# A change to a kernel

A Trainium2 kernel in raw Bass. Each change is traced through the code before it is run; then its result is given, and at the end why.

## The inputs

From the reference program:

~~~python
D_MODEL = 1024
BATCH = 1
SEQ = 1024
DEPTH = 2
Q_BLOCK = 128
NEG_INF = -1e30
MLA_HEADS = 8
MLA_Q_LORA = 256
MLA_KV_LORA = 128
MLA_NOPE_DIM = 64
MLA_ROPE_DIM = 32
MLA_V_DIM = 64
MLA_QK_DIM = MLA_NOPE_DIM + MLA_ROPE_DIM
ROPE_THETA = 10000.0
CONV_CHANNELS = 512
CONV_WIDTH = 31
MIX0_IN = MLA_Q_LORA + MLA_KV_LORA + MLA_ROPE_DIM + 2 * CONV_CHANNELS
MIX0_OUT = MLA_HEADS * MLA_V_DIM + CONV_CHANNELS
NSA_HEADS = 16
NSA_KV_GROUPS = 2
NSA_HEADS_PER_GROUP = NSA_HEADS // NSA_KV_GROUPS
NSA_HEAD_DIM = 64
NSA_KV_WIDTH = NSA_KV_GROUPS * NSA_HEAD_DIM
NSA_IN = NSA_HEADS * NSA_HEAD_DIM + 6 * NSA_KV_WIDTH + 3 * NSA_HEADS
CMP_BLOCK = 32
CMP_STRIDE = 16
CMP_HIDDEN = 128
SLC_BLOCK = 64
SLC_TOP_N = 8
WINDOW = 256
FORCE_SCORE = 1e4
MOE_GROUPS = 4
MOE_EXPERTS_PER_GROUP = 8
MOE_EXPERTS = MOE_GROUPS * MOE_EXPERTS_PER_GROUP
MOE_TOP_K = 2
MOE_HIDDEN = 256
MOE_ROW_BLOCK = 128
kernel_name = "hybrid_mla_conformer_nsa_hmoe"
~~~

## The kernel

This version passes the check below. Parts that the changes do not touch are left out, as marked.

~~~python
from contextlib import ExitStack
import numpy as np
import concourse.bass as bass
from concourse import mybir
F32 = mybir.dt.float32
I32 = mybir.dt.int32
U32 = mybir.dt.uint32
ALU = mybir.AluOpType
ACT = mybir.ActivationFunctionType
X_AXIS = mybir.AxisListType.X
P = 128
SEQ = 1024
TILES = SEQ // P
TILE_ORDER = (0, 7, 1, 6, 2, 5, 3, 4)
D = 1024
CHUNKS = D // P
BANK = 512
# ... lines 18 to 34 left out
class Phase:
# ... lines 36 to 43 left out
    def sb(self, name, shape, dt=F32):
        return self.stack.enter_context(self.nc.sbuf_tensor(f"{self.name}_{name}", shape, dt))
    def ps(self, name, shape=(P, BANK)):
        return self.stack.enter_context(self.nc.psum_tensor(f"{self.name}_{name}", list(shape), F32))
    def sem(self, name):
        s = self.stack.enter_context(self.nc.semaphore(f"{self.name}_{name}"))
        Phase.numbers.append(s.num)
        return s
# ... lines 52 to 54 left out
    for first, last in zip([n for n in numbers if n - 1 not in numbers], ends):
# ... lines 56 to 60 left out
        self.eng, self.sem, self.n = eng, sem, 0
    def link(self, ins):
        self.n += 1
        ins.then_inc(self.sem, 1)
        self.eng.wait_ge(self.sem, self.n)
def over(ap, shape):
    return ap.broadcast_to(list(shape))
# ... lines 68 to 330 left out
def project_out(nc, name, layer, o_cols, w_view, x_rows, early_w, early_here, ident, logits, h_dram, x_kept, A, mask_room=None):
# ... lines 332 to 338 left out
    with Phase(nc, name) as ph:
# ... lines 340 to 354 left out
        w_here = (early_here, ph.sem("w_here"))
# ... lines 356 to 514 left out
def mla_inputs(nc, latents, lat_sum, q_cols, k_cols, v_rows, conv, gated, taps, conv_bias, conv_out_cols, ln_g, ln_b,
# ... lines 516 to 525 left out
    with Phase(nc, "mlain") as ph:
# ... lines 527 to 546 left out
        GROUPS = HEADS2 // 4
# ... lines 548 to 550 left out
        with nc.Block() as block:
            @block.gpsimd
            def _(pool):
# ... lines 554 to 557 left out
                for t in range(TILES):
                    if t >= 2:
                        pool.wait_ge(turned, GROUPS * (t - 1))
# ... lines 561 to 646 left out
            def _(act):
# ... lines 648 to 651 left out
                def copy_latent(t):
# ... lines 653 to 655 left out
                    act.activation(lat_cols[:, t % 2, :, :], lat_turn[:, 0:3 * P].rearrange("p (c n) -> p c n", c=3),
                                   ACT.Copy).then_inc(lat_copied, 1)
                def take(t):
                    act.wait_ge(up_done, 2 * t + 1)
                    if t >= 2:
                        act.wait_ge(turned, GROUPS * (t - 1))
                    act.activation(qk[:, t % 2, 0:MLA_HEADS, :], q_up[:, 0:UP].rearrange("p (h d) -> p h d", d=QK),
                                   ACT.Copy).then_inc(qk_copied, 1)
                    kv = kv_up[:, :].rearrange("p (h d) -> p h d", d=NOPE + V_DIM)
                    act.wait_ge(up_done, 2 * t + 2)
                    act.activation(qk[:, t % 2, MLA_HEADS:, 0:NOPE], kv[:, :, 0:NOPE], ACT.Copy).then_inc(qk_copied, 1)
                    act.activation(v_rows[:, t, :].rearrange("p (h d) -> p h d", d=V_DIM), kv[:, :, NOPE:],
                                   ACT.Copy).then_inc(qk_copied, 1)
# ... lines 669 to 673 left out
                def columns(t):
                    for g in range(GROUPS):
                        n = GROUPS * t + g
                        act.wait_ge(turned, n + 1)
                        act.activation(head_columns(n), turn[n % 2][0:QK, :].rearrange("p (h n) -> p h n", h=4),
                                       ACT.Copy).then_inc(out_act, 1)
# ... lines 680 to 700 left out
                act.wait_ge(own, 3)
# ... lines 702 to 726 left out
            def _(dve):
                def reduce(t):
# ... lines 729 to 732 left out
                    dve.tensor_reduce(ssum[:, b, :], sq[:, b], X_AXIS, ALU.add).then_inc(reduced, 1)
# ... lines 734 to 736 left out
                    dve.reciprocal(ssum[:, b, :], ssum[:, b, :]).then_inc(mean_ready, 1)
                def rotate(t):
# ... lines 739 to 742 left out
                    dve.tensor_tensor(rows, rows, over(rstd[:, b, :].unsqueeze(2), (P, HEADS2, QK)), ALU.mult).then_inc(scaled, 1)
# ... lines 744 to 773 left out
                def conv_variance(h):
# ... lines 775 to 777 left out
                    dve.reciprocal(conv_inv[:, part(h)], conv_inv[:, part(h)]).then_inc(conv_mean, 1)
# ... lines 779 to 782 left out
                dve.tensor_scalar(lat_sum[:, 0, :], lat_sum[:, 0, :], 1.0 / Q_LORA, RMS_EPS, ALU.mult, ALU.add).then_inc(own, 1)
                dve.tensor_scalar(lat_sum[:, 1, :], lat_sum[:, 1, :], 1.0 / KV_LORA, RMS_EPS, ALU.mult, ALU.add).then_inc(own, 1)
                dve.wait_ge(own, 2)
                dve.reciprocal(lat_sum[:, :, :], lat_sum[:, :, :]).then_inc(own, 1)
# ... lines 787 to 818 left out
def attend(nc, name, steps, ident, loads=None, prepare=None):
    S = len(steps)
# ... lines 821 to 836 left out
    def wide(s):
        return BR > 1 and steps[s]["branches"][0]["blocks"] * P > BANK
    with Phase(nc, name) as ph:
# ... lines 840 to 863 left out
        with nc.Block() as block:
# ... lines 865 to 869 left out
            def _(pe):
# ... lines 871 to 875 left out
                def score(s, r):
                    st, br = steps[s], steps[s]["branches"][r]
                    if s:
                        pe.wait_ge(masked, SUB * s if r or wide(s) or BR == 1 else SUB * (s - 1) + 2)
# ... lines 880 to 962 left out
            def _(dve):
# ... lines 964 to 980 left out
                def inverse(s, r):
                    dve.wait_ge(exp_done, SUB * s + 2 * (r + 1))
                    b, at = s % BUFS, slice(2 * r, 2 * r + 2)
                    dve.reciprocal(inv[:, b, at], total[:, b, at]).then_inc(inv_ready, 1)
# ... lines 985 to 1046 left out
GROUPS = 4
PER_GROUP = 8
EXPERTS = GROUPS * PER_GROUP
TOP_K = 2
# ... lines 1051 to 1056 stand in the diff
CAP = P // 2
MORE_BLOCKS = 18
MORE_GROUP = 6
BLOCKS = UNITS + MORE_BLOCKS
WEIGHT_BUFS = 6
# ... lines 1062 to 1072 stand in the diff
        return [unit]
    first = WIDE + 2 * (unit - WIDE)
    return [first, first + 1]
SEQUENCE = unit_sequence()
# ... lines 1077 to 1079 left out
PAIRS_BEFORE = [sum(len(p) == 2 for p in PLACES[:n]) for n in range(UNITS + 1)]
def pool_semaphores(nc, layer):
    counts = {"x": ROW_BUFS, "y": 1}
    return {k: [nc.alloc_semaphore(f"pool{layer}_{k}{i}") for i in range(n)] for k, n in counts.items()}
GATE, UP, DOWN = range(3)
def load_expert(eng, A, layer, e, w, here):
# ... lines 1086 to 1089 left out
def load_place(eng, A, layer, i, order, w, w_here):
    n, place = LOADS[i]
    e = eng.value_load(order[place:place + 1, 0:1], min_val=0, max_val=EXPERTS - 1)
    load_expert(eng, A, layer, e, w[i % WEIGHT_BUFS], w_here[i % WEIGHT_BUFS])
def load_router(nc, layer, w, bias, here, A):
    with nc.allow_non_contiguous_dma(reason="small weights, once"):
        nc.sync.dma_start(w[:, :, 0:GROUPS], A["moe_router_group"][layer].rearrange("(p c) n -> p c n", p=P)).then_inc(here, 16)
        nc.sync.dma_start(w[:, :, GROUPS:], A["moe_router_expert"][layer].rearrange("(p c) n -> p c n", p=P)).then_inc(here, 16)
    nc.sync.dma_start(bias[:, 0:GROUPS], A["moe_router_group_b"][layer].partition_broadcast(P)).then_inc(here, 16)
    nc.sync.dma_start(bias[:, GROUPS:], A["moe_router_expert_b"][layer].partition_broadcast(P)).then_inc(here, 16)
# ... lines 1100 to 1106 stand in the diff
        STEPS = SEQ // P
        ROUND = 1.5 * 2 ** 23
        HALF_TILES = T // 2
        HALF_NARROW = NARROW // 2
# ... lines 1111 to 1132 left out
        group_hot = ph.sb("group_hot", [P, T, G4])
        code = ph.sb("code", [P, 1 + TOP_K, T])
        picked = ph.sb("picked", [P, T, G4, E8])
        inner = ph.sb("inner", [P, T, E8])
        inner_top = ph.sb("inner_top", [P, TOP_K, T])
        hot = ph.sb("hot", [P, TOP_K, T, E8])
        chosen = ph.sb("chosen", [P, TOP_K, T, G4, E8])
        member = ph.sb("member", [P, EXPERTS, T])
        so_far = ph.sb("so_far", [P, EXPERTS, T])
        exceeds = ph.sb("exceeds", [P, EXPERTS, STEPS])
        extra = ph.sb("extra", [P, EXPERTS])
        later = ph.sb("later", [P, EXPERTS])
        beyond = ph.sb("beyond", [P, EXPERTS, T])
# ... lines 1146 to 1161 stand in the diff
            def _(sp):
                sp.wait_ge(order_ready, 1)
                loads(sp)
            @block.gpsimd
            def _(pool):
                def count_off(to, pattern, base, per_partition=0):
                    pool.iota(to, pattern=pattern, base=base, channel_multiplier=per_partition,
                              allow_small_or_imprecise_dtypes=True).then_inc(made, 1)
                count_off(rank_code[:, :], [[-1, E8]], E8)
                pool.memset(not_before[:, :], 0.0).then_inc(made, 1)
                pool.memset(carry[:, :, :], 1.0).then_inc(made, 1)
                count_off(token[:, :], [[P, T]], -SEQ, 1)
                for g in range(GROUPS):
                    first = g * PER_GROUP
                    count_off(tie[:, first:first + 1], [[1, 1]], 2 * (GROUPS - g) * SEQ * EXPERTS)
# ... lines 1177 to 1179 left out
                count_off(turn_no[:, :], [[1, MORE_BLOCKS]], 0)
                count_off(steps[:, :], [[P, STEPS]], 0)
                count_off(row_no[:, :], [[1, P]], 0)
                count_off(block_no[:, :], [[1, BLOCKS]], 0)
                count_off(no_token[:, :], [[1, 1]], SEQ, 1)
                pool.wait_ge(made, MADE)
                pool.memset(carry[:, :, 0], 0.0).then_inc(carry_made, 1)
                pool.affine_select(out=not_before[:, :], in_=not_before[:, :], compare_op=ALU.is_gt, fill=-1.0, base=0,
# ... lines 1188 to 1193 stand in the diff
                pe.wait_ge(exps_ready, 3)
                pe.wait_ge(carry_made, 2)
                pe.matmul(rank_ps[:, 0:T * EXPERTS], not_before[:, :], member[:, :, :].rearrange("p e t -> p (e t)"),
                          start=True, stop=False)
                pe.wait_ge(summed, 1)
                pe.matmul(total_ps[:, 0:EXPERTS], ones[:, :], so_far[:, :, T - 1], start=True, stop=True).then_inc(ranked, 1)
                pe.matmul(rank_ps[:, 0:T * EXPERTS], ones[:, :], so_far[:, :, :].rearrange("p e t -> p (e t)"),
                          start=False, stop=True).then_inc(ranked, 1)
# ... lines 1202 to 1219 stand in the diff
                def first_hot(to, values, top, codes, width, n):
                    mine.link(dve.tensor_reduce(top, values, X_AXIS, ALU.max))
                    mine.link(dve.tensor_tensor(to, values, over(top.unsqueeze(2), (P, T, width)), ALU.is_equal))
                    mine.link(dve.tensor_tensor(to, to, over(codes.unsqueeze(1), (P, T, width)), ALU.mult))
                    mine.link(dve.tensor_reduce(code[:, n, :], to, X_AXIS, ALU.max))
                    mine.link(dve.tensor_tensor(to, to, over(code[:, n, :].unsqueeze(2), (P, T, width)), ALU.is_equal))
                dve.wait_ge(made, 1)
                group = logits[:, :, 0:G4]
                first_hot(group_hot[:, :, :], group, group_top[:, :], rank_code[:, E8 - G4:], G4, 0)
                dve.tensor_tensor(parts[:, :, :], group, over(group_top[:, :].unsqueeze(2), (P, T, G4)),
                                  ALU.subtract).then_inc(exps_ready, 1)
                mine.link(dve.tensor_tensor(picked[:, :, :, :], logits[:, :, G4:].rearrange("p t (g e) -> p t g e", g=G4),
                                            over(group_hot[:, :, :].unsqueeze(3), (P, T, G4, E8)), ALU.mult))
                mine.link(dve.tensor_reduce(inner[:, :, :], picked[:, :, :, :].rearrange("p t g e -> p t e g"),
                                            X_AXIS, ALU.add))
# ... lines 1235 to 1238 left out
                dve.tensor_tensor(ratio[:, :], inner_top[:, 1, :], inner_top[:, 0, :], ALU.subtract).then_inc(exps_ready, 1)
                for k in range(TOP_K):
                    mine.link(dve.tensor_tensor(chosen[:, k], over(group_hot[:, :, :].unsqueeze(3), (P, T, G4, E8)),
                                                over(hot[:, k].unsqueeze(2), (P, T, G4, E8)), ALU.mult))
                dve.tensor_tensor(member[:, :, :].rearrange("p e t -> p t e"), chosen[:, 0].rearrange("p t g e -> p t (g e)"),
                                  chosen[:, 1].rearrange("p t g e -> p t (g e)"), ALU.add).then_inc(exps_ready, 1)
                dve.wait_ge(exps_ready, 3)
                dve.wait_ge(made, MADE)
# ... lines 1247 to 1252 stand in the diff
                mine.link(dve.scalar_tensor_tensor(out=key[:, :], in0=total, scalar=float(EXPERTS), in1=tie[:, :],
                                                   op0=ALU.mult, op1=ALU.add))
                mine.link(dve.tensor_tensor(ahead[:, :, :], over(key[:, :].unsqueeze(1), every), over(key[:, :].unsqueeze(2), every),
                                            ALU.is_gt))
                mine.link(dve.tensor_reduce(place[:, :], ahead[:, :, :], X_AXIS, ALU.add))
                mine.link(dve.tensor_scalar(narrow[:, :], place[:, :], float(WIDE), None, ALU.is_ge))
                mine.link(dve.tensor_tensor_scan(nth[:, :], ones[:, 0:EXPERTS], narrow[:, :], 0.0, ALU.mult, ALU.add))
# ... lines 1260 to 1269 left out
                dve.tensor_copy(order[:, :], order_f[:, :]).then_inc(order_ready, 1)
# ... lines 1271 to 1284 left out
                wide = (P, EXPERTS, T)
                dve.wait_ge(ranked, 2)
# ... lines 1287 to 1300 left out
                mine.link(dve.tensor_tensor(from_row[:, :, :], over(token[:, :].unsqueeze(1), (P, TOP_K, T)), row_f[:, :, :],
                                            ALU.subtract))
                for k in range(TOP_K):
                    mine.link(dve.tensor_tensor(block_hot[:, k], over(block_no[:, :].unsqueeze(1), (P, T, BLOCKS)),
                                                over(block_f[:, k, :].unsqueeze(2), (P, T, BLOCKS)), ALU.is_equal))
                    dve.tensor_tensor(token_hot[:, k], block_hot[:, k], over(from_row[:, k, :].unsqueeze(2), (P, T, BLOCKS)),
                                      ALU.mult).then_inc(token_hot_ready, 1)
                    for half in range(2):
                        part = slice(half * HALF_TILES, (half + 1) * HALF_TILES)
                        dve.tensor_tensor(row_hot[:, k, part], over(row_no[:, :].unsqueeze(1), (P, HALF_TILES, P)),
                                          over(row_f[:, k, part].unsqueeze(2), (P, HALF_TILES, P)), ALU.is_equal
# ... lines 1312 to 1318 stand in the diff
    R = ROW_BUFS
    LAST = UNITS - 1
    ROW_USES = len(range(0, UNITS, R))
    WEIGHT_USES = len(range(0, EXPERTS, B))
    with Phase(nc, name) as ph:
        column = ph.sb("column", [P, 1], I32)
        x_cols = ph.sb("x_cols", [P, 2, CHUNKS, P])
# ... lines 1326 to 1346 stand in the diff
        column_ready, x_here, y_sent = ph.sem("column"), pool_sems["x"], pool_sems["y"][0]
        (x_turned, x_act, x_dve, gu_done, sig_ready, silu_ready, hid_ready, down_done, y_act, y_dve, rows_ready, rows_turned) = (
            ph.sem(n) for n in ("x_turned", "x_act", "x_dve", "gu", "sig", "silu", "hid", "down", "y_act", "y_dve", "rows_ready",
# ... lines 1350 to 1357 left out
        def blocks_used(eng):
            eng.wait_ge(more_ready, 1)
# ... lines 1360 to 1368 left out
        with nc.Block() as block:
# ... lines 1370 to 1380 left out
            def _(pool):
# ... lines 1382 to 1393 left out
                def add_to_tokens(s, rows):
                    pool.indirect_dma_start(out=x_kept, out_offset=bass.IndirectOffsetOnAxis(ap=rows.bitcast(U32), axis=0),
# ... lines 1396 to 1400 left out
                for n in range(UNITS):
                    u = SEQUENCE[n]
                    if n + AHEAD < UNITS:
                        gather_first(n + AHEAD)
                    if n:
                        pool.wait_ge(y_sent, 16 * n)
# ... lines 1407 to 1413 stand in the diff
                    add_to_tokens(n % 2, index[:, u:u + 1])
                def extra(j):
                    pool.wait_ge(x_turned, j + (UNITS + LEAD))
                    pool.wait_ge(y_sent, j * 16 + 16 * UNITS)
                    pool.tensor_copy(extra_gate[:, :], gates[:, bass.ds(j + UNITS, 1)]).then_inc(column_ready, 1)
                    pool.tensor_copy(column[:, :], index[:, bass.ds(j + UNITS, 1)]).then_inc(column_ready, 1)
# ... lines 1420 to 1423 left out
                    pool.tensor_tensor(beat[:, 2:3], beat[:, 0:1], beat[:, 0:1], ALU.add)
                    add_to_tokens(0, column[:, :])
                extras(pool, extra, used)
# ... lines 1427 to 1438 stand in the diff
                    pe.wait_ge(x_dve, n + LEAD)
                    spread = x_rows[:, s, :].rearrange("n (p c) -> n c p", c=CHUNKS)
                    for c in range(CHUNKS):
# ... lines 1442 to 1449 left out
                def gate_up_wide(n, s, b, use):
                    pe.wait_ge(w_here[s], use * 48)
# ... lines 1452 to 1460 left out
                def gate_up_pair(n):
                    for i in range(FIRST_LOAD[n], FIRST_LOAD[n + 1]):
                        pe.wait_ge(w_here[i % B], (i // B + 1) * 48)
# ... lines 1464 to 1477 left out
                def turn_hidden(n):
                    pairs = PAIRS_BEFORE[n]
                    pe.wait_ge(rows_ready, pairs + 1)
# ... lines 1481 to 1534 left out
            def _(act):
# ... lines 1536 to 1542 left out
                def weigh_y(n, b, gate):
                    act.wait_ge(down_done, n + (LEAD + 1))
                    act.activation(y[:, b, 0:BANK], y_ps[0][:, :], ACT.Copy, scale=gate).then_inc(y_act, 1)
                copy_x(act, copy, 0, 0, 0, x_act)
                sigmoid(0, 0)
                copy_x(act, copy, 1, 1, 0, x_act)
                for n in range(UNITS):
                    u = SEQUENCE[n]
                    if n + 1 < UNITS:
# ... lines 1552 to 1559 stand in the diff
                def extra(j):
                    n = j + UNITS
                    copy_x(act, copy, n, 0, 0, x_act)
                    sigmoid(n, 0)
# ... lines 1564 to 1568 left out
            def _(dve):
# ... lines 1570 to 1578 left out
                def hidden_pair(n):
                    silu(n, n % 2)
                    pairs = PAIRS_BEFORE[n]
                    if pairs:
                        dve.wait_ge(rows_turned, pairs)
# ... lines 1584 to 1589 left out
                def take_hidden(n):
                    dve.wait_ge(rows_turned, PAIRS_BEFORE[n] + 1)
                    dve.wait_ge(down_done, n + (LEAD - 1))
                    dve.tensor_copy(hid[:, n % 2, :], hid_ps[:, 0:HIDDEN]).then_inc(hid_ready, 1)
# ... lines 1594 to 1610 stand in the diff
                    mine.link(dve.tensor_scalar(more_f[:, 0:MORE_BLOCKS], more_f[:, 0:MORE_BLOCKS], float(EXPERTS - 1), None, ALU.min))
                    total = extra_end[0:1, EXPERTS - 1:]
                    size = float(MORE_GROUP)
                    for i in range(MORE_BLOCKS // MORE_GROUP):
# ... lines 1615 to 1626 stand in the diff
                        hidden(n + 1)
                    if n + 2 < UNITS:
# ... lines 1629 to 1636 stand in the diff
                def extra(j):
                    n = j + UNITS
                    copy_x(dve, dve.tensor_copy, n, 0, 1, x_dve)
                    hidden_wide(n, 0)
# ... lines 1641 to 1653 left out
def take_unit(dve, source, pe_pair, cmp_pair, kind, half, copied):
    for g in range(KV_GROUPS):
        rows = slice(g * HD, (g + 1) * HD)
        for part in range(2):
# ... lines 1658 to 1661 left out
            dve.tensor_tensor(to.rearrange("p (n l) -> p n l", l=CMP_HALF), source[rows, skip:].rearrange("p (n l) -> p n l", l=CMP_HALF),
                              over(pe_pair[rows, kind, part, :].unsqueeze(1), (HD, n, CMP_HALF)), ALU.add).then_inc(copied, 1)
def second_norm(nc, x_rows, used, y_sent, gain_cols, gain_here, ident, h_cols, w_in, w_view, w_cmp_here, w_q_here, w_kv_here,
                cmp_pair, pe_rows, pe_pair, pe_here, x_view, loads):
    HALF_TILES = TILES // 2
    with Phase(nc, "next") as ph:
# ... lines 1668 to 1675 left out
        whole, squared, own, mean_ready, rstd_ready, rows_ready, turned, copied, unit_done, unit_copied, pe_turned, pe_ready = (
            ph.sem(n) for n in ("whole", "squared", "own", "mean", "rstd", "rows", "turned", "copied", "unit_done", "unit_copied",
# ... lines 1678 to 1683 left out
        with nc.Block() as block:
# ... lines 1685 to 1688 left out
            def _(sp):
                sp.wait_ge(whole, 1)
                for t in range(TILES):
                    if t == HALF_TILES:
                        sp.dma_start(w_in[:, :, KC:KS], w_view[:, :, KC:KS]).then_inc(w_cmp_here, 16)
                    sp.dma_start(x_rows[:, t, :], x_view[:, t, :]).then_inc(x_here[t], 16)
# ... lines 1695 to 1734 left out
            def _(act):
                def statistic(t):
# ... lines 1737 to 1739 left out
                    act.activation(square[:, :], x_rows[:, t, :], ACT.Square, accum_out=total[:, t:t + 1]).then_inc(squared, 1)
                def scale(t):
# ... lines 1742 to 1746 left out
                    act.activation(h_rows[:, t % 2, :], x_rows[:, t, :], ACT.Copy, scale=rstd[:, t:t + 1]).then_inc(rows_ready, 1)
# ... lines 1748 to 1754 left out
            def _(dve):
                def statistic(t):
                    dve.wait_ge(squared, t + 1)
                    dve.tensor_scalar(mean[:, t:t + 1], total[:, t:t + 1], 1.0 / D, RMS_EPS, ALU.mult, ALU.add).then_inc(own, 1)
                    dve.wait_ge(own, t + 1)
                    dve.reciprocal(mean[:, t:t + 1], mean[:, t:t + 1]).then_inc(mean_ready, 1)
# ... lines 1761 to 1780 left out
                        unit_half(0)
                unit_half(1)
def moe(nc, layer, logits, more, ident, ones, h_dram, x_kept, y, spare_w, pool_sems, A):
# ... lines 1784 to 1793 stand in the diff
        order_ready = ph.sem("order_ready")
# ... lines 1795 to 1809 stand in the diff
GROUP_HEADS = NSA_HEADS // KV_GROUPS
HD = 64
Q_WIDTH = NSA_HEADS * HD
# ... lines 1813 to 1826 left out
CAUSAL_WIDTH = sum(t + 1 for t in range(TILES)) * P
# ... lines 1828 to 1833 left out
    def link(self, ins):
        self.n += 1
        ins.then_inc(self.sem, 1)
        self.eng.wait_ge(self.sem, self.i * self.per_turn + self.n)
KC = Q_WIDTH
KS = Q_WIDTH + 2 * KV_WIDTH
def nsa_inputs(nc, h_cols, w_in, w_q_here, w_kv_here, q_cols, k_cols, v_rows, cmp_pair, pe_pair, w1, w2, cmp_gain, cmp_here, k_cmp_pair,
# ... lines 1841 to 1846 left out
    with Phase(nc, "nsain") as ph:
# ... lines 1848 to 1855 left out
        gate_ps = ph.ps("gate_ps")
# ... lines 1857 to 1859 left out
        both = KV_GROUPS * N_CMP
# ... lines 1861 to 1874 left out
        with nc.Block() as block:
# ... lines 1876 to 1961 left out
            def _(act):
# ... lines 1963 to 1966 left out
                def take_queries(t):
# ... lines 1968 to 1971 left out
                    act.activation(rows[:, b, 0:NSA_HEADS, :].rearrange("p h d -> p (h d)"), q_ps[:, :], ACT.Copy).then_inc(copied, 1)
                    act.wait_ge(copied, 4 * t + 1)
                    take_squares(t, 0)
                def take_keys_and_gates(t):
# ... lines 1976 to 1978 left out
                    act.activation(rows[:, b, NSA_HEADS:, :].rearrange("p (r h) d -> p r (h d)", r=2), kv[:, :, 0, :],
                                   ACT.Copy).then_inc(copied, 1)
                    act.activation(v_rows[:, t, :, :], kv[:, :, 1, :], ACT.Copy).then_inc(copied, 1)
# ... lines 1982 to 1984 left out
                    act.activation(gates[:, :, :, t].rearrange("p h r -> p r h"),
                                   gate_ps[:, 0:NSA_IN - GATES].rearrange("p (r h) -> p r h", r=BRANCHES),
                                   ACT.Copy).then_inc(copied, 1)
                def root(t, part):
                    act.wait_ge(own, 4 * t + 2 * (part + 1))
# ... lines 1990 to 1992 left out
                def columns(t):
                    for g in (0, 2):
                        act.wait_ge(turned, GR * t + g + 1)
                        act.activation(column_place(t, g), turn[g][:, :].rearrange("p (h n) -> p h n", h=4),
                                       ACT.Copy).then_inc(out_act, 1)
# ... lines 1998 to 2016 left out
            def _(dve):
# ... lines 2018 to 2022 left out
                def normalise(t, part):
# ... lines 2024 to 2028 left out
                    dve.tensor_reduce(total[:, heads], square[:, heads, :], X_AXIS, ALU.add).then_inc(reduced, 1)
# ... lines 2030 to 2036 left out
                def columns(t):
# ... lines 2038 to 2043 left out
                    for copy in range(2):
                        dve.tensor_tensor(twice[:, b, :, copy, :].rearrange("p (r g) d -> p r g d", r=2),
                                          rows[:, b, NSA_HEADS:].rearrange("p (r g) d -> p r g d", r=2),
                                          over(head_gain[:, 1:3, :].unsqueeze(2), (P, 2, KV_GROUPS, HD)), ALU.mult).then_inc(rows_ready, 1)
# ... lines 2048 to 2058 left out
                def compress_keys(cmp_mine):
# ... lines 2060 to 2064 left out
                    dve.reciprocal(cmp_total[:, :], cmp_total[:, :]).then_inc(mean_ready, 1)
# ... lines 2066 to 2113 left out
WINDOW_WIDTH = TILES * WIN_BLOCKS * P
# ... lines 2115 to 2123 left out
class Masks:
    def __init__(self, ph, room, side, dram, A):
        at = 0
        self.all, self.dram, self.A = room, dram, A
# ... lines 2128 to 2141 left out
    def store(self, sp):
        sp.wait_ge(self.pool_done, 1)
        sp.wait_ge(self.free_set, 1)
        wide = CAUSAL_WIDTH + WINDOW_WIDTH
        sp.dma_start(self.dram[:, 0:wide], self.all[:, 0:wide]).then_inc(self.stored, 16)
        sp.dma_start(self.dram[:, wide:], self.tail).then_inc(self.stored, 16)
# ... lines 2148 to 2169 left out
        mine = Own(pool, self.pool_own)
# ... lines 2171 to 2200 left out
def compressed(nc, q_cols, k_cmp_pair, v_cmp_pair, near_cmp, seen_cmp, fixed, free, slopes, small_here, near_here, gates, near, chosen,
# ... lines 2202 to 2206 left out
    with Phase(nc, "cmpatt") as ph:
# ... lines 2208 to 2222 left out
        (cleared, scored, taken, own, shifted, exped, weighted, p_ready, gated, added, turned, copied, valued, out_ready) = (
            ph.sem(n) for n in ("cleared", "scored", "taken", "own", "shifted", "exped", "weighted", "p_ready", "gated",
                                "added", "turned", "copied", "valued", "out_ready"))
        gates_ready = ph.sem("gates_ready")
        with nc.Block() as block:
            @block.gpsimd
            def _(pool):
# ... lines 2230 to 2232 left out
                for i in range(PAIRS):
                    b, total_of = i % 2, p_sum[:, i // PER_GROUP_PAIRS, :, 1:W + 1]
                    pool.wait_ge(weighted, i + 1)
# ... lines 2236 to 2281 left out
            def _(act):
                def exps(i):
# ... lines 2284 to 2286 left out
                    for t in range(TILES):
                        for h in range(2):
                            act.activation(e[:, i % 2, t, h, 0:W], e[:, i % 2, t, h, 0:W], ACT.Exp, scale=SLOPES[2 * i + h],
                                           bias=bias[:, i % 2, t, h:h + 1], accum_out=total[:, i % 2, t, h:h + 1]).then_inc(exped, 1)
                def outputs(i):
                    for half in range(2):
                        act.wait_ge(valued, 2 * i + half + 1)
                        act.activation(o_all[:, i * SEQ + half * BANK:i * SEQ + (half + 1) * BANK], o_ps[half][:, :],
                                       ACT.Copy).then_inc(out_ready, 1)
                flat = gates[:, :, :, :].rearrange("p h r t -> p (h r t)")
                act.activation(flat, flat, ACT.Sigmoid).then_inc(gates_ready, 1)
                exps(0)
                for i in range(PAIRS):
# ... lines 2300 to 2303 left out
                    for half in range(2):
# ... lines 2305 to 2307 left out
                        act.activation(p_cols[:, i % 2, half * BANK:(half + 1) * BANK], t_ps[half][:, :], ACT.Copy).then_inc(copied, 1)
                outputs(PAIRS - 1)
            @block.vector
            def _(dve):
                mine = Own(dve, own)
                def shift(i):
# ... lines 2314 to 2319 left out
                    dve.tensor_tensor(rows, s_ps[b][:, :].rearrange("p (t h w) -> p t h w", t=TILES, h=2)[:, :, :, 0:W],
                                      over(near_cmp[:, :, :].unsqueeze(2), SHAPE), ALU.add).then_inc(taken, 1)
                    dve.wait_ge(taken, i + 1)
                    mine.link(dve.tensor_reduce(top[:, :, :], rows, X_AXIS, ALU.max))
                    if i >= 2:
                        dve.wait_ge(exped, 2 * TILES * (i - 1))
# ... lines 2326 to 2380 left out
def nsa_attention(nc, q_cols, k_cols, v_rows, near, chosen, left_out, window, slopes, gates, o_all, ident, loads):
# ... lines 2382 to 2386 left out
    order = sorted(due)
# ... lines 2388 to 2398 left out
        mine = slice(g * HD, (g + 1) * HD)
# ... lines 2400 to 2489 left out
def layer0(nc, A, x_rows, logits, ident, ones, rows_to_clear, h_dram, x_kept, mask_dram):
    q_cols = x_rows
    x_view = A["x"].rearrange("b (t p) d -> p (b t) d", p=P)
    with Phase(nc, "layer0") as ph:
# ... lines 2494 to 2502 left out
        with Phase(nc, "l0a") as inner:
# ... lines 2504 to 2521 left out
            with Phase(nc, "l0b") as early:
                w_in = early.sb("w_in", [P, CHUNKS, MIX0_IN])
                gain = early.sb("gain", [P, D])
                w_here, gain_here = early.sem("w_here"), early.sem("gain_here")
# ... lines 2526 to 2552 left out
def trunk(nc, A, out):
    h_dram = nc.dram_tensor("h_rows", (SEQ + P, D), F32).ap()
    mask_dram = nc.dram_tensor("masks", (P, MASK_WIDTH), F32).ap()
    x_kept = [nc.dram_tensor("x_kept", (SEQ, D), F32).ap(), out[0]]
    Phase.numbers.clear()
    pool_sems = [pool_semaphores(nc, layer) for layer in range(2)]
    with Phase(nc, "trunk") as ph:
        x_rows = ph.sb("x_rows", [P, TILES, D])
        ident = ph.sb("ident", [P, P])
        ones = ph.sb("ones", [P, P])
        shared = ph.sb("gates_or_logits", [P, NSA_HEADS * BRANCHES * TILES])
        logits = shared[:, 0:TILES * LOGITS].rearrange("p (t n) -> p t n", t=TILES)
        nsa_gates = shared[:, :].rearrange("p (h b t) -> p h b t", h=NSA_HEADS, b=BRANCHES)
        more = ph.sb("more", [1, MORE_BLOCKS + 1], I32)
# ... lines 2567 to 2594 left out
~~~

## The check

Each version is built for the chip and then run in the instruction-level simulator with its race detector on. The run must end, and the outputs must be finite and agree with the reference within bounds. A version can fail by a data race, a semaphore race, a deadlock, NaN or inf, wrong values, a read of memory that it has not written, or a refusal by the build. The simulator fills memory that was never written with NaN and refuses most reads of bytes that still belong to an earlier tile. The race detector takes semaphore waits and drains, with what follows from them, as order. Queue order serves between TensorE's matmuls and transposes, except in the row-tile case below; on another engine it does not order a compute instruction's write after an earlier compute instruction's read, whatever the distance. It also counts as data races, when nothing orders them, two engines on one PSUM bank and 32-partition quadrant, reads included; two matmuls from different row tiles of one tiling mode into one bank and quadrant; and two Pool instructions in which different Q7 cores both read or both write the same 16 partitions, the cores being counted from each operand's start partition. A wait on an engine's compute instruction covers its earlier compute instructions. Most reads of SBUF or PSUM bytes last written under another tensor's name are refused, padding included.

## Change 1, to the kernel above

~~~diff
--- before.py
+++ after.py
@@ -1051,6 +1051,7 @@
 HIDDEN = 256
 LOGITS = GROUPS + EXPERTS
 FIXED = GROUPS
+LOADED_AHEAD = 2
 WIDE = 18
 NARROW = EXPERTS - WIDE
 UNITS = WIDE + NARROW // 2
@@ -1062,11 +1063,12 @@
 ROW_BUFS = 4
 def unit_sequence():
     wide, pairs = list(range(WIDE)), list(range(WIDE, UNITS))
-    units = wide[:4]
-    wide = wide[4:]
-    while pairs or wide:
-        units += pairs[:1] + wide[:2]
-        pairs, wide = pairs[1:], wide[2:]
+    units = wide[:2]
+    wide = wide[2:]
+    for n in range(len(pairs)):
+        take = 3 if n in (2, 4) else 2
+        units += pairs[n:n + 1] + wide[:take]
+        wide = wide[take:]
     return units
 def places_of(unit):
     if unit < WIDE:
@@ -1100,7 +1102,7 @@
 def spin(pe, ident, spare, count):
     for _ in range(count):
         pe.transpose(spare[:, 0:P], ident[:, :], ident[:, :])
-def route(nc, name, logits, ident, ones, index, order, order_ready, row_hot, block_hot, parts, ratio, extra_end, turn_no,
+def route(nc, name, logits, ident, ones, index, order, order_ready, gates, extra_end, turn_no,
           x_rows, loads):
     with Phase(nc, name) as ph:
         T, G4, E8 = TILES, GROUPS, PER_GROUP
@@ -1146,16 +1148,24 @@
         mine_only = ph.sb("mine_only", [P, T, EXPERTS])
         slot_f = ph.sb("slot_f", [P, TOP_K, T])
         block_f = ph.sb("block_f", [P, TOP_K, T])
+        row_hot = ph.sb("row_hot", [P, TOP_K, T, P])
         row_f = ph.sb("row_f", [P, TOP_K, T])
-        token_hot = ph.sb("token_hot", [P, TOP_K, T, BLOCKS])
+        listed = ph.sb("listed", [P, TOP_K, T, 2, BLOCKS])
+        token_hot, gate_hot = listed[:, :, :, 0, :], listed[:, :, :, 1, :]
+        parts = ph.sb("parts", [P, T, G4])
+        ratio = ph.sb("ratio", [P, T])
+        block_hot = ph.sb("block_hot", [P, TOP_K, T, BLOCKS])
+        group_weight = ph.sb("group_weight", [P, T])
+        share = ph.sb("share", [P, T])
+        token_gates = ph.sb("token_gates", [P, TOP_K, T])
         from_row = ph.sb("from_row", [P, TOP_K, T])
         no_token = ph.sb("no_token", [P, 1])
         spare = ph.ps("spare")
         rank_ps = ph.ps("rank_ps")
         total_ps = ph.ps("total_ps")
         index_ps = ph.ps("index_ps")
-        (made, carry_made, own, exps_ready, summed, ranked, token_hot_ready, row_hot_ready, indexed) = (ph.sem(n) for n in (
-            "made", "carry_made", "own", "exps_ready", "summed", "ranked", "token_hot", "row_hot", "indexed"))
+        (made, carry_made, own, exps_ready, exped, weighted, summed, ranked, token_hot_ready, gate_hot_ready, row_hot_ready, indexed) = (ph.sem(n) for n in (
+            "made", "carry_made", "own", "exps_ready", "exped", "weighted", "summed", "ranked", "token_hot", "gate_hot", "row_hot", "indexed"))
         MADE = 11 + 2 * GROUPS
         with nc.Block() as block:
             @block.sync
@@ -1188,6 +1198,11 @@
                                    pattern=[[1, P]], channel_multiplier=-1).then_inc(carry_made, 1)
                 for b in range(ROW_BUFS):
                     pool.memset(x_rows[:, b, :], 0.0)
+                pool.wait_ge(weighted, 1)
+                for k in range(TOP_K):
+                    pool.wait_ge(token_hot_ready, k + 1)
+                    pool.tensor_tensor(gate_hot[:, k], block_hot[:, k], over(token_gates[:, k, :].unsqueeze(2), (P, T, BLOCKS)),
+                                       ALU.mult).then_inc(gate_hot_ready, 1)
             @block.tensor
             def _(pe):
                 spin(pe, ident, spare, 48)
@@ -1202,18 +1217,19 @@
                 spin(pe, ident, spare, 66)
                 for k in range(TOP_K):
                     pe.wait_ge(token_hot_ready, k + 1)
+                    pe.wait_ge(gate_hot_ready, k + 1)
                     for t in range(T):
                         if t % HALF_TILES == 0:
                             pe.wait_ge(row_hot_ready, 2 * k + t // HALF_TILES + 1)
-                        last = pe.matmul(index_ps[:, 0:BLOCKS], row_hot[:, k, t, :], token_hot[:, k, t, :],
+                        last = pe.matmul(index_ps[:, 0:2 * BLOCKS], row_hot[:, k, t, :], listed[:, k, t, :, :].rearrange("p n b -> p (n b)"),
                                          start=(k == 0 and t == 0), stop=(k == TOP_K - 1 and t == T - 1))
                 last.then_inc(indexed, 1)
             @block.scalar
             def _(act):
                 act.wait_ge(exps_ready, 1)
-                act.activation(parts[:, :, :], parts[:, :, :], ACT.Exp)
+                act.activation(parts[:, :, :], parts[:, :, :], ACT.Exp).then_inc(exped, 1)
                 act.wait_ge(exps_ready, 2)
-                act.activation(ratio[:, :], ratio[:, :], ACT.Exp)
+                act.activation(ratio[:, :], ratio[:, :], ACT.Exp).then_inc(exped, 1)
             @block.vector
             def _(dve):
                 mine = Own(dve, own)
@@ -1247,6 +1263,13 @@
                 dve.wait_ge(carry_made, 2)
                 dve.tensor_tensor_scan(so_far[:, :, :].rearrange("p e t -> p (e t)"), carry[:, :, :].rearrange("p e t -> p (e t)"),
                                        member[:, :, :].rearrange("p e t -> p (e t)"), 0.0, ALU.mult, ALU.add).then_inc(summed, 1)
+                dve.wait_ge(exped, 2)
+                mine.link(dve.tensor_reduce(group_weight[:, :], parts[:, :, :], X_AXIS, ALU.add))
+                mine.link(dve.reciprocal(group_weight[:, :], group_weight[:, :]))
+                mine.link(dve.tensor_scalar(share[:, :], ratio[:, :], 1.0, None, ALU.add))
+                mine.link(dve.reciprocal(share[:, :], share[:, :]))
+                mine.link(dve.tensor_tensor(token_gates[:, 0, :], share[:, :], group_weight[:, :], ALU.mult))
+                dve.tensor_tensor(token_gates[:, 1, :], token_gates[:, 0, :], ratio[:, :], ALU.mult).then_inc(weighted, 1)
                 dve.wait_ge(ranked, 1)
                 every = (P, EXPERTS, EXPERTS)
                 total = total_ps[:, 0:EXPERTS]
@@ -1312,7 +1335,8 @@
                                           ).then_inc(row_hot_ready, 1)
                 dve.wait_ge(indexed, 1)
                 dve.tensor_scalar(index[:, :], index_ps[:, 0:BLOCKS], no_token[:, 0:1], None, ALU.add)
-def experts(nc, name, layer, w, w_here, ident, ones, index, order, order_ready, more, row_hot, block_hot, parts, ratio,
+                dve.tensor_copy(gates[:, :], index_ps[:, BLOCKS:2 * BLOCKS])
+def experts(nc, name, layer, w, w_here, ident, ones, index, order, order_ready, more, gates,
             extra_end, turn_no, x_rows, h_dram, x_kept, y, pool_sems, A):
     LEAD = 4
     B = WEIGHT_BUFS
@@ -1326,21 +1350,14 @@
         sig = ph.sb("sig", [P, 2, HIDDEN])
         hid = ph.sb("hid", [P, 2, HIDDEN])
         hid_rows = ph.sb("hid_rows", [P, HIDDEN])
-        gates = ph.sb("gates", [P, BLOCKS])
-        group_weight = ph.sb("group_weight", [P, TILES])
-        share = ph.sb("share", [P, TILES])
-        token_gates = ph.sb("token_gates", [P, TOP_K, TILES])
-        gate_hot = ph.sb("gate_hot", [P, TOP_K, TILES, BLOCKS])
         passed = ph.sb("passed", [1, MORE_BLOCKS, EXPERTS])
         more_f = ph.sb("more_f", [1, MORE_BLOCKS + 1])
         over_groups = ph.sb("over_groups", [1, MORE_BLOCKS // MORE_GROUP])
-        own, gate_hot_ready, more_ready = ph.sem("own"), ph.sem("gate_hot"), ph.sem("more")
+        own, more_ready = ph.sem("own"), ph.sem("more")
         extra_gate = ph.sb("extra_gate", [P, 1])
         beat = ph.sb("beat", [P, 3])
         set_up = ph.sem("set_up")
-        gate_ps = ph.ps("gate_ps")
         hid_ps = ph.ps("hid_ps")
-        gates_done, gates_ready = ph.sem("gates_done"), ph.sem("gates_ready")
         x_ps = [ph.ps(f"x_ps{i}") for i in range(2)]
         gu_ps = [ph.ps(f"gu_ps{i}") for i in range(2)]
         y_ps = [ph.ps(f"y_ps{i}") for i in range(2)]
@@ -1407,7 +1424,6 @@
                     if n == LAST:
                         pool.memset(beat[:, :], 0.0).then_inc(set_up, 1)
                         pool.wait_ge(set_up, 1)
-                        pool.wait_ge(gates_ready, 1)
                         used = blocks_used(pool)
                         kept["used"] = used
                     wait_for_y(n)
@@ -1427,12 +1443,6 @@
             @block.tensor
             def _(pe):
                 count_up(pe, (x_turned, gu_done, down_done))
-                for k in range(TOP_K):
-                    pe.wait_ge(gate_hot_ready, k + 1)
-                    for t in range(TILES):
-                        last = pe.matmul(gate_ps[:, 0:BLOCKS], row_hot[:, k, t, :], gate_hot[:, k, t, :],
-                                         start=(k == 0 and t == 0), stop=(k == TOP_K - 1 and t == TILES - 1))
-                last.then_inc(gates_done, 1)
                 def turn_x(n, s, b, use):
                     pe.wait_ge(x_here[s], use * 16)
                     pe.wait_ge(x_act, n + LEAD)
@@ -1552,8 +1562,6 @@
                         sigmoid(n + 1, (n + 1) % 2)
                     if n + 2 < UNITS:
                         copy_x(act, copy, n + 2, n % 2, 0, x_act)
-                    if n == 0:
-                        act.wait_ge(gates_ready, 1)
                     if n >= 2:
                         act.wait_ge(y_sent, 16 * (n - 1))
                     weigh_y(n, n % 2, gates[:, u:u + 1])
@@ -1594,17 +1602,8 @@
                 def weigh_y(n, b, gate):
                     dve.wait_ge(down_done, n + (LEAD + 1))
                     dve.tensor_scalar(y[:, b, BANK:], y_ps[1][:, :], gate, None, ALU.mult).then_inc(y_dve, 1)
-                def weigh_rows():
+                def count_extra():
                     mine = Own(dve, own)
-                    mine.link(dve.tensor_reduce(group_weight[:, :], parts[:, :, :], X_AXIS, ALU.add))
-                    mine.link(dve.reciprocal(group_weight[:, :], group_weight[:, :]))
-                    mine.link(dve.tensor_scalar(share[:, :], ratio[:, :], 1.0, None, ALU.add))
-                    mine.link(dve.reciprocal(share[:, :], share[:, :]))
-                    mine.link(dve.tensor_tensor(token_gates[:, 0, :], share[:, :], group_weight[:, :], ALU.mult))
-                    mine.link(dve.tensor_tensor(token_gates[:, 1, :], token_gates[:, 0, :], ratio[:, :], ALU.mult))
-                    for k in range(TOP_K):
-                        dve.tensor_tensor(gate_hot[:, k], block_hot[:, k], over(token_gates[:, k, :].unsqueeze(2), (P, TILES, BLOCKS)),
-                                          ALU.mult).then_inc(gate_hot_ready, 1)
                     mine.link(dve.tensor_tensor(passed[:, :, :], over(extra_end[0:1, :].unsqueeze(1), (1, MORE_BLOCKS, EXPERTS)),
                                                 over(turn_no[0:1, :].unsqueeze(2), (1, MORE_BLOCKS, EXPERTS)), ALU.is_le))
                     mine.link(dve.tensor_reduce(more_f[:, 0:MORE_BLOCKS], passed[:, :, :], X_AXIS, ALU.add))
@@ -1615,12 +1614,10 @@
                         mine.link(dve.tensor_scalar(over_groups[:, i:i + 1], total, i * size, size, ALU.is_gt, ALU.mult))
                     mine.link(dve.tensor_reduce(more_f[:, MORE_BLOCKS:], over_groups[:, :], X_AXIS, ALU.add))
                     dve.tensor_copy(more[:, :], more_f[:, :]).then_inc(more_ready, 1)
-                weigh_rows()
-                dve.wait_ge(gates_done, 1)
-                dve.tensor_copy(gates[:, :], gate_ps[:, 0:BLOCKS]).then_inc(gates_ready, 1)
                 copy_x(dve, dve.tensor_copy, 0, 0, 1, x_dve)
                 hidden(0)
                 copy_x(dve, dve.tensor_copy, 1, 1, 1, x_dve)
+                count_extra()
                 for n in range(UNITS):
                     u = SEQUENCE[n]
                     if n + 1 < UNITS:
@@ -1629,8 +1626,6 @@
                         copy_x(dve, dve.tensor_copy, n + 2, n % 2, 1, x_dve)
                     if n + 1 < UNITS and paired(n + 1):
                         take_hidden(n + 1)
-                    if n == 0:
-                        dve.wait_ge(gates_ready, 1)
                     if n >= 2:
                         dve.wait_ge(y_sent, 16 * (n - 1))
                     weigh_y(n, n % 2, gates[:, u:u + 1])
@@ -1784,10 +1779,7 @@
     with Phase(nc, f"moe{layer}") as ph:
         index = ph.sb("index", [P, BLOCKS], I32)
         order = ph.sb("order", [P, 1], I32)
-        row_hot = ph.sb("row_hot", [P, TOP_K, TILES, P])
-        block_hot = ph.sb("block_hot", [P, TOP_K, TILES, BLOCKS])
-        parts = ph.sb("parts", [P, TILES, GROUPS])
-        ratio = ph.sb("ratio", [P, TILES])
+        gates = ph.sb("gates", [P, BLOCKS])
         extra_end = ph.sb("extra_end", [P, EXPERTS])
         turn_no = ph.sb("turn_no", [P, MORE_BLOCKS])
         x_rows = ph.sb("x", [P, ROW_BUFS, D])
@@ -1795,15 +1787,15 @@
         with Phase(nc, f"moew{layer}") as wp:
             w = [wp.sb(f"w{s}", [P, 3, CHUNKS * HIDDEN])[:, :, :] for s in range(WEIGHT_BUFS - 1)] + [spare_w]
             w_here = [wp.sem(f"here{s}") for s in range(WEIGHT_BUFS)]
-            for s in range(FIXED):
+            for s in range(LOADED_AHEAD):
                 load_expert(nc.sync, A, layer, s * PER_GROUP, w[s], w_here[s])
             def loads(sp):
-                for i in range(FIXED, WEIGHT_BUFS):
+                for i in range(LOADED_AHEAD, WEIGHT_BUFS):
                     load_place(sp, A, layer, i, order, w, w_here)
-            route(nc, f"route{layer}", logits, ident, ones, index, order, order_ready, row_hot, block_hot, parts, ratio,
+            route(nc, f"route{layer}", logits, ident, ones, index, order, order_ready, gates,
                   extra_end, turn_no, x_rows, loads)
-            return experts(nc, f"experts{layer}", layer, w, w_here, ident, ones, index, order, order_ready, more, row_hot,
-                           block_hot, parts, ratio, extra_end, turn_no, x_rows, h_dram, x_kept, y, pool_sems, A)
+            return experts(nc, f"experts{layer}", layer, w, w_here, ident, ones, index, order, order_ready, more, gates,
+                           extra_end, turn_no, x_rows, h_dram, x_kept, y, pool_sems, A)
 NSA_HEADS = 16
 PAIRS = NSA_HEADS // 2
 KV_GROUPS = 2
~~~

### Trace

**1. Hunks in order.**
- `LOADED_AHEAD = 2` is new; `unit_sequence` is rewritten.
- `route` loses the arguments `row_hot, block_hot, parts, ratio` and gains `gates`.
- `route` now allocates those four tensors itself. It adds `listed` (token and gate halves), `group_weight`, `share`, `token_gates`, and semaphores `exped`, `weighted`, `gate_hot_ready`.
- Pool in `route` computes `gate_hot`; PE multiplies `2 * BLOCKS` columns into `index_ps`; ScalarE increments `exped`; VectorE computes the token weights and copies `gates`.
- `experts` loses the gate tensors, the bank `gate_ps`, the gate matmuls, and all `gates_ready` and `gates_done` waits. `count_extra` moves after `copy_x(1)`.
- `moe` allocates `gates` and loads two experts before routing instead of four.

**2. Does the sequence still name every unit once?** UNITS = 18 + 14 // 2 = 25, and the pairs are 18..24. It starts with 0, 1, leaving 16 wide units. The takes for n = 0..6 are 2, 2, 3, 2, 3, 2, 2, which sum to 16. The total is 2 + 7 + 16 = 25. Pairs stand at positions 2, 5, 8, 12, 15, 19, 22, never adjacent, and the last two units are wide as before. `PAIRS_BEFORE` and `UNITS` keep consistent lengths.

**3. Do the preloaded weights match the first loads?** The first two units are wide 0 and 1, so loads 0 and 1 use places 0 and 1. The `tie` values `2 * (GROUPS - g) * SEQ * EXPERTS` put experts 0, 8, 16, 24 in places 0..3. `s * PER_GROUP` for s = 0, 1 gives experts 0 and 8, which agrees. Loads 2..5 come through `load_place` with `range(LOADED_AHEAD, WEIGHT_BUFS)`, after `sp.wait_ge(order_ready, 1)`. Load 2 is now the first place of pair 18. Keeping four fixed loads would have put the wrong expert in slot 2; the change to two avoids that. Each of the six slots gets one initial load, so the 48 count stays right.

**4. Does a pair at position 2 break the pipeline start?** In the loop at n = 1, VectorE runs `hidden(2)`, then `take_hidden(2)`. That waits `rows_turned` 1 and `down_done` 2 + 3 = 5. With LEAD = 4 counted up first, 5 means unit 0 is down, which precedes unit 1's down on PE and needs no hidden work of unit 2. At n = 4 the pair at 5 waits `down_done` 8, unit 3 down, and `rows_turned` 2. The pair at 22 waits `rows_turned` 7 and `down_done` 25, unit 20 down. The pair's weight wait uses `FIRST_LOAD[n]`: loads 2 and 3, slots 2 and 3, first use 48. The reload loop is left out; a runtime index by load would follow the new sequence, but that cannot be seen.

**5. Are the exponentials ordered before their new readers?** ScalarE increments `exped` on both activations. VectorE does `dve.wait_ge(exped, 2)` before reading `parts` and `ratio`. ScalarE needs `exps_ready` 1 and 2, both incremented earlier on VectorE, so there is no cycle. Every intermediate goes through `mine.link`; `token_gates[:, 0, :]` is linked before the last product reads it. That product increments `weighted`, and a wait on it covers the earlier writes too.

**6. Is Pool's product ordered and legal?** It waits `weighted` 1, then `token_hot_ready` k + 1. The VectorE line writing `block_hot[:, k]` is linked before the `token_hot` instruction that increments, so `block_hot[:, 0]` is visible at 1 and `block_hot[:, 1]` at 2. All operands are in SBUF and start at partition 0, so the Q7 cores keep their own partitions. The Trainium skill's GPSIMD page makes cross-core reads of Pool output the danger; neither product reads the other's. The output is `listed[:, k, :, 1, :]`, while VectorE writes `listed[:, k, :, 0, :]`: 172-byte runs, interleaved but disjoint.

**7. Does Pool reach those waits?** Before them stand `made`, `carry_made` work and the `x_rows` memsets. VectorE needs `carry_made` 2 before the scan, and Pool finishes that before waiting on `weighted`. VectorE never waits on `gate_hot_ready`. PE waits it only after both `ranked` increments, so the chain Pool, VectorE, PE has no loop.

**8. The combined matmul.** `listed[:, k, t, :, :]` rearranges to 86 adjacent fp32 columns, within the 512 of a bank. PE waits both halves and `row_hot_ready`: 1, 2 for k = 0 and 3, 4 for k = 1. All 86 columns are written before each read. A single start at k = 0, t = 0 clears the bank, the other 15 matmuls accumulate, and the last increments `indexed`. The PSUM page's warning on two open groups does not apply: this is one group. Columns 43..85 sum the gate of each token by row, exactly what `gate_ps` held.

**9. Who reads `gates` without a semaphore?** `dve.tensor_copy(gates[:, :], index_ps[:, BLOCKS:2 * BLOCKS])` has no increment. Neither has the neighbouring `index` write, which Pool uses in `experts`. Both rest on the end of `route`'s Block; its ending code is not printed. The new copy stands directly after the `index` instruction and gets whatever ordering that one gets. `index_ps` has no writer after `indexed`.

**10. Removed waits.** `gates_done`, `gate_hot_ready` and `gates_ready` vanish in `experts` with their increments; no printed use is left. `y` is still protected by `y_sent` from n = 2, and `y_ps` by `down_done`.

**11. Can late `more_ready` deadlock?** `count_extra` now follows `copy_x(1)`, which needs gathers, PE turns and unit 0's hidden work. Pool calls `blocks_used` only at LAST. The printed starts of PE and ScalarE show no such wait. The sync queue's place is left out, but unit 0 needs only weights issued in `route`.

**12. Space.** In `route` the peak grows by gate_hot 2752, gates 172 and small vectors of 128 bytes, about 3 KB. Printed parts: trunk 35404 bytes, `moe` 16932, weights 5 * 24576 = 122880, printed `route` tensors about 26500. That is near 201700 against about 212800. Unprinted ones include `ahead` 4096, `carry` 1024, `not_before` 512 and `row_no` 512, roughly 7.5 KB in all. The estimate is 209 KB-decimal, about 3.7 KB spare; the full total cannot be formed, so a refusal remains a risk. PSUM in `route` stays at four banks and falls in `experts`.

**13. Weighing.** No printed line shows a fault. The riskiest new access is PE's read of the gate half of `listed`, closed by `pe.wait_ge(gate_hot_ready, k + 1)`. Residual doubts are SBUF space and the unseen reload code under the new sequence. The forecast is that the version passes.

Verdict before the run: it passes the check (chance of passing: 80 in 100).

### Result

The version passed the check. It also gave the right result on a Trainium2 chip.

## Why change 1 passed

A near version failed with a data race:

~~~text
PsumBankConflict: PSUM bank conflict (core 0): Activation READ(route0_index_ps) and the earlier DVE READ(route0_index_ps) both use PSUM bank 3, partitions 0-31, and nothing orders them: the earlier instruction is DVE instruction #718 and engine Activation is only synchronized with DVE instructions through #717.
[cut]
~~~

From that version to this one:

~~~diff
--- before.py
+++ after.py
@@ -1231,6 +1231,4 @@
                 act.wait_ge(exps_ready, 2)
                 act.activation(ratio[:, :], ratio[:, :], ACT.Exp).then_inc(exped, 1)
-                act.wait_ge(indexed, 1)
-                act.activation(gates[:, :], index_ps[:, BLOCKS:2 * BLOCKS], ACT.Copy)
             @block.vector
             def _(dve):
@@ -1338,4 +1336,5 @@
                 dve.wait_ge(indexed, 1)
                 dve.tensor_scalar(index[:, :], index_ps[:, 0:BLOCKS], no_token[:, 0:1], None, ALU.add)
+                dve.tensor_copy(gates[:, :], index_ps[:, BLOCKS:2 * BLOCKS])
 def experts(nc, name, layer, w, w_here, ident, ones, index, order, order_ready, more, gates,
             extra_end, turn_no, x_rows, h_dram, x_kept, y, pool_sems, A):
@@ -1796,5 +1795,6 @@
             route(nc, f"route{layer}", logits, ident, ones, index, order, order_ready, gates,
                   extra_end, turn_no, x_rows, loads)
-            return experts(nc, f"experts{layer}", layer, w, w_here, ident, ones, index, order, order_ready, more, gates, extra_end, turn_no, x_rows, h_dram, x_kept, y, pool_sems, A)
+            return experts(nc, f"experts{layer}", layer, w, w_here, ident, ones, index, order, order_ready, more, gates,
+                           extra_end, turn_no, x_rows, h_dram, x_kept, y, pool_sems, A)
 NSA_HEADS = 16
 PAIRS = NSA_HEADS // 2
~~~

The weak place is the second result packed into `index_ps`. The matmul now fills `0:2 * BLOCKS`, that is 86 fp32 columns of one bank, so the row indices and the gates share that bank. Both must be read out after `indexed`.

Here VectorE does both reads: `dve.tensor_scalar(index[:, :], index_ps[:, 0:BLOCKS], ...)` and then `dve.tensor_copy(gates[:, :], index_ps[:, BLOCKS:2 * BLOCKS])`. One engine reads the bank, after `dve.wait_ge(indexed, 1)`, so no second engine can meet it there.

The near version had ScalarE wait on the same `indexed` and copy the gate half. That wait ordered each reader after PE, but not the readers against each other. The message names an Activation READ and an earlier DVE READ of `route0_index_ps`, both in PSUM bank 3, partitions 0-31, with ScalarE synchronized only through DVE #717 and not #718. Its DVE instruction is likely the `tensor_scalar`. Disjoint columns do not help.

The message shows the rule, and the Trainium skill's PSUM page states it: two engines on one bank and 32-partition quadrant collide, read against read included. The chip run of this version gave the right result; no chip run of the near version is shown.

The trace in hindsight. The forecast was right. Step 8 (one group, 86 columns, 15 accumulating matmuls) and step 9 (the copy directly after the `index` instruction) come nearest. Step 9 asked only about writers of `index_ps` and a missing semaphore; it never asked whether a second engine reads the bank. Step 13 then named PE's read of `listed` as the riskiest access. One detail is false: step 11 says that unit 0 needs only weights issued in `route`, but `moe` issues them with `load_expert` before it calls `route`. They are still issued before `experts`, so the conclusion of that step stands.

The result settles the space doubt of step 12, which rested on guessed sizes of unprinted tensors, the unseen reload code of step 4, the Block ending of step 9 and the unseen sync queue of step 11, for this check.

To carry over. When a change packs two results into one PSUM bank, list every engine that reads the bank after the matmul: a shared wait on the matmul does not order two reading engines against each other, even on disjoint columns.
